# A change to a kernel

A Trainium2 kernel in Tile. Each change is traced through the code before it is run; then its result is given, and at the end why.

## The inputs

From the reference program:

~~~python
D_MODEL = 2048
BATCH = 1
SEQ = 256
DEPTH = 1
N_BRANCH = 4
BRANCH_W = 512
ML_HEADS = 4
ML_DQK = 64
ML_DV = 128
ML_CHUNK = 128
ML_CONV = 3
ATT_WINDOW = (128, 512, 2048)
ATT_DIL = (1, 4, 16)
ATT_NGROUP = 3
ATT_HEADS = 8
ATT_DH = 64
ATT_W = ATT_NGROUP * ATT_HEADS * ATT_DH
SG_CHUNK = 128
SG_GROUPS = 4
SG_DG = BRANCH_W // SG_GROUPS
POOL_WINDOWS = (2, 4, 8, 16)
POOL_DG = BRANCH_W // len(POOL_WINDOWS)
N_EGROUPS = 4
EXP_PER_GROUP = 8
N_EXPERTS = N_EGROUPS * EXP_PER_GROUP
TOP_K = 2
D_EXPERT = 512
MOE_BLOCK = 128
ALPHA = (2.0 * DEPTH) ** 0.25
BETA = (8.0 * DEPTH) ** -0.25
LN_EPS = 1e-5
NEG = -1e30
IN_SIZES = (ML_HEADS * ML_DQK, ML_HEADS * ML_DQK, ML_HEADS * ML_DV, ML_HEADS * ML_DV, 2 * 2 * ML_HEADS,
            ATT_W, ATT_W, ATT_W, BRANCH_W, BRANCH_W, BRANCH_W)
D_IN = sum(IN_SIZES)
IN_SPLITS = tuple(int(c) for c in np.cumsum(IN_SIZES)[:-1])
kernel_name = "hybrid_bidir_mlstm_dilattn_sgmlp_pool_hmoe"
_first_inputs = setup_inputs
~~~

The reference program's inputs, by name, type and shape:

~~~text
x: float32 [1, 256, 2048]
w_in: float32 [1, 2048, 7696]
ml_conv_w: float32 [1, 3, 512]
ml_gate_b: float32 [1, 2, 2, 4]
ml_norm_w: float32 [1, 512]
sg_ln_g: float32 [1, 512]
sg_ln_b: float32 [1, 512]
sg_w: float32 [1, 4, 128, 128]
sg_b: float32 [1, 4, 128]
pool_w: float32 [1, 4, 128, 128]
pool_scale: float32 [1, 512]
w_gate: float32 [1, 2048, 8192]
b_gate: float32 [1, 8192]
w_branch: float32 [1, 4, 512, 2048]
w_out: float32 [1, 2048, 2048]
ln1_g: float32 [1, 2048]
ln1_b: float32 [1, 2048]
w_router_group: float32 [1, 2048, 4]
b_router_group: float32 [1, 4]
w_router_expert: float32 [1, 2048, 32]
b_router_expert: float32 [1, 32]
w_exp_gate: float32 [1, 32, 2048, 512]
w_exp_up: float32 [1, 32, 2048, 512]
w_exp_down: float32 [1, 32, 512, 2048]
ln2_g: float32 [1, 2048]
ln2_b: float32 [1, 2048]
~~~

## The kernel

This version passes the check below. Parts that the changes do not touch are left out, as marked.

~~~python
from contextlib import ExitStack
import concourse.bass as bass
import concourse.tile as tile
from concourse import mybir
from concourse.bass import ds
from concourse.masks import make_identity
from concourse._compat import with_exitstack
F32 = mybir.dt.float32
F32R = mybir.dt.float32r
I32 = mybir.dt.int32
AF = mybir.ActivationFunctionType
OP = mybir.AluOpType
AX = mybir.AxisListType.X
PSUM = bass.MemoryType.PSUM
P = 128
T = 256
D = 2048
KT = D // P
NB = 4
NE = 32
CAP = 64
DE = 512
ALPHA = 2.0 ** 0.25
EPS = 1e-5
NEG = -1e30
# ... lines 26 to 31 stand in the diff
    V, S, G, PE = nc.vector, nc.scalar, nc.gpsimd, nc.tensor
# ... lines 33 to 41 stand in the diff
        return big.tile([P, 4096], dt, tag=tag, name=name)
    def sm(name):
# ... lines 44 to 49 stand in the diff
    G.memset(ones, 1.0)
    upper = glob.tile([P, P], F32, name="upper")
    G.memset(upper, 1.0)
    G.affine_select(upper, upper, pattern=[[1, P]], compare_op=OP.is_gt, fill=0.0, base=0, channel_multiplier=-1)
    rows = glob.tile([84, P], F32, name="rows")
    nc.sync.dma_start(rows[0:64], a["b_gate"].rearrange("(m p) -> m p", p=P))
    nc.sync.dma_start(rows[64:68], a["ml_norm_w"].rearrange("(m p) -> m p", p=P))
    nc.sync.dma_start(rows[68:72], a["pool_scale"].rearrange("(m p) -> m p", p=P))
    nc.sync.dma_start(rows[72:84], a["ml_conv_w"].rearrange("j (m p) -> (j m) p", p=P))
    cols = glob.tile([P, 84], F32, name="cols")
    pt = sm("pt_cols")
    PE.transpose(pt[:, :84], rows, ident[:84, :84])
    V.tensor_copy(cols, pt[:, :84])
    bgate = cols[:, 0:64]
    mlnw = cols[:, 64:68]
    plsc = cols[:, 68:72]
    convw = cols[:, 72:84]
    xh = big_tile("b1", F32R, "xh").rearrange("p (k t) -> p k t", k=KT)
    xl = big_tile("b2", F32R, "xl").rearrange("p (k t) -> p k t", k=KT)
# ... lines 69 to 75 stand in the diff
    def load_split(view, k0, c0, w):
        r = rawp.tile([P, KC, w], F32, tag="raw", name="wraw")
        nc.sync.dma_start(r, view[:, k0:k0 + KC, c0:c0 + w])
        h = splp.tile([P, KC, w], F32R, tag="hi", name="whi")
# ... lines 80 to 90 stand in the diff
                for k in range(KC):
                    kk = k0 + k
                    for i, (wt, x) in enumerate(((h, rh), (h, rl), (l, rh))):
                        PE.matmul(o, wt[:, k, b:b + P], x[:, kk, :],
                                  start=(kk == 0 and i == 0 and (m % 2 == 0)), stop=(kk == nk - 1 and i == 2),
                                  skip_group_check=True)
        return (ps, ps5) if ps5 is not None else ps
    def dense_N(view, nk, c0, rh, rl):
        ps = acc2("ps_n")
        for k0 in range(0, nk, KC):
            h, l = load_split(view, k0, c0, 512)
            for th in range(2):
                o = ps[:, th * 512:(th + 1) * 512]
                for k in range(KC):
                    kk = k0 + k
                    t = slice(th * P, (th + 1) * P)
                    for i, (x, wt) in enumerate(((rh, h), (rh, l), (rl, h))):
                        PE.matmul(o, x[:, kk, t], wt[:, k, :], start=(kk == 0 and i == 0),
                                  stop=(kk == nk - 1 and i == 2))
        return ps
    win = a["w_in"].rearrange("(p k) c -> p k c", p=P)
    wgv = a["w_gate"].rearrange("(p k) c -> p k c", p=P)
# ... lines 113 to 119 stand in the diff
        qk = m5[:, 1032:2056].rearrange("p (m t) -> p m t", m=4)
        vaug = m5[:, 2056:3088].rearrange("p (s h d) -> p s h d", s=2, h=4)
        so = m6[:, 0:1024].rearrange("p (m t) -> p m t", m=4)
# ... lines 123 to 129 stand in the diff
            V.tensor_scalar(qk[:, m], qkp[:, m, 0:256], convw[:, m:m + 1], None, op0=OP.mult)
            for j in (1, 2):
                V.scalar_tensor_tensor(qk[:, m], qkp[:, m, j:j + 256], convw[:, 4 * j + m:4 * j + m + 1], qk[:, m],
                                       op0=OP.mult, op1=OP.add)
        S.activation(m5[:, 1032:2056], m5[:, 1032:2056], AF.Silu)
        V.tensor_scalar(m5[:, 1032:1544], m5[:, 1032:1544], 0.125, None, op0=OP.mult)
        ps = dense_N(win, KT, MV, xh, xl)
        V.memset(vaug[:, :, :, 128:129], 1.0)
        for s in range(2):
            S.activation(vaug[:, s, :, 0:128], ps[:, s * 512:(s + 1) * 512].rearrange("p (h d) -> p h d", h=4), AF.Copy)
        ps, ps5 = dense_T(win, KT, MO, (0, 128, 256, 384, 400), xh, xl, w=528)
        S.activation(m6[:, 0:1024], ps, AF.Sigmoid)
        gs = mix.tile([P, T], F32, name="gs")
        V.tensor_copy(gs[96:128], ps5[96:128, :T])
        NR = 64
        rt = lambda n: mix.tile([NR, T], F32, tag=n, name=n)
        zi, zf = rt("zi"), rt("zf")
        gb = mix.tile([NR, 2], F32, name="gb")
        for t in (zi, zf, gb):
            G.memset(t, 0.0)
        for d in range(2):
            for j, z in enumerate((zi, zf)):
                nc.gpsimd.dma_start(z[32 * d:32 * d + 4], gs[112 + 8 * d + 4 * j:116 + 8 * d + 4 * j])
                nc.gpsimd.dma_start(gb[32 * d:32 * d + 4, j:j + 1], a["ml_gate_b"][d, j].rearrange("(h o) -> h o", o=1))
        V.tensor_scalar(zi, zi, gb[:, 0:1], None, op0=OP.add)
        V.tensor_scalar(zf, zf, gb[:, 1:2], None, op0=OP.add)
        e, w, y, den = rt("e"), rt("w"), rt("y"), rt("den")
        V.scalar_tensor_tensor(e, zf, -1.0, zf, op0=OP.mult, op1=OP.max)
        S.activation(e, e, AF.Exp, scale=-1.0)
        V.tensor_scalar(w, e, 1.0, None, op0=OP.add)
        S.activation(y, w, AF.Ln)
        V.tensor_scalar(w, w, 1.0, None, op0=OP.subtract)
        V.tensor_scalar(den, w, 0.0, None, op0=OP.is_equal)
        V.tensor_tensor(w, w, den, op=OP.add)
        V.tensor_tensor(y, y, den, op=OP.add)
        V.reciprocal(w, w)
        V.tensor_tensor(y, y, w, op=OP.mult)
        V.tensor_tensor(y, y, e, op=OP.mult)
        lf = den
        V.scalar_tensor_tensor(lf, zf, 0.0, y, op0=OP.min, op1=OP.subtract)
        fl2, zi2 = rt("fl2"), rt("zi2")
        for dst, src in ((fl2, lf), (zi2, zi)):
            V.tensor_copy(dst[0:32], src[0:32])
            V.tensor_copy(dst[32:64], src[32:64, ::-1])
        on = rt("on")
        G.memset(on, 1.0)
        bc = rt("w")
        V.tensor_tensor_scan(bc, on, fl2, 0.0, op0=OP.mult, op1=OP.add)
        aa = zi2
        V.tensor_tensor(aa, zi2, bc, op=OP.subtract)
        mm = rt("y")
        V.tensor_tensor_scan(mm, aa, aa, 0.0, op0=OP.max, op1=OP.max)
        flr = rt("e")
        V.tensor_tensor(flr, bc, mm, op=OP.add)
        S.activation(flr, flr, AF.Exp, scale=-1.0)
        arow, nmrow, frow = rt("zi"), rt("zf"), rt("den")
        for dst, src, sc in ((arow, aa, 1.0), (nmrow, mm, -1.0), (frow, flr, 1.0)):
            V.tensor_scalar(dst[0:32], src[0:32], sc, None, op0=OP.mult)
# ... lines 188 to 190 left out
        for dst, src in ((acol, arow), (fcol, frow)):
            pt = sm("pt_rows")
# ... lines 193 to 195 left out
        stat = mix.tile([P, 8, 6], F32, name="stat")
        mv = mix.tile([P, 8, 2], F32, name="mv")
        for h in range(4):
            pr = slice(64 * (h % 2), 64 * (h % 2) + 64)
# ... lines 200 to 205 left out
            for d in range(2):
# ... lines 207 to 209 left out
                pT = {}
# ... lines 211 to 222 left out
                for t in range(2):
                    src = [s for s in range(2) if (s <= t if d == 0 else s >= t)]
# ... lines 225 to 242 left out
        epsc = glob.tile([P, 1], F32, name="epsc")
# ... lines 244 to 247 left out
        for h in range(4):
            pt = sm("pt_h")
# ... lines 250 to 258 left out
        ps = dense_T(win, KT, SU, (0, 128, 256, 384), xh, xl)
# ... lines 260 to 265 left out
        bsb = mix.tile([P, 512], F32, name="bsb")
        for dst, nm in ((lng, "sg_ln_g"), (lnb, "sg_ln_b"), (bsb, "sg_b")):
            r = mix.tile([1, 512], F32, tag="brow", name="brow")
            nc.gpsimd.dma_start(r, a[nm].rearrange("(o c) -> o c", o=1))
            G.partition_broadcast(dst, r)
        ps = dense_N(win, KT, SV, xh, xl)
        v = m6[:, 3072:4096].rearrange("p (s c) -> p s c", s=2)
        S.activation(m6[:, 3072:4096], ps, AF.Gelu_apprx_tanh)
        sstat = mix.tile([P, 2, 6], F32, name="sstat")
        smv = mix.tile([P, 2, 2], F32, name="smv")
        srs = mix.tile([P, 2], F32, name="srs")
        for c in range(2):
            V.bn_stats(sstat[:, c], v[:, c])
            V.bn_aggr(smv[:, c], sstat[:, c])
        S.activation(srs, smv[:, :, 1], AF.Sqrt, bias=epsc)
        V.reciprocal(srs, srs)
        for c in range(2):
            V.tensor_scalar(v[:, c], v[:, c], smv[:, c, 0:1], srs[:, c:c + 1], op0=OP.subtract, op1=OP.mult)
            V.tensor_tensor(v[:, c], v[:, c], lng, op=OP.mult)
            V.tensor_tensor(v[:, c], v[:, c], lnb, op=OP.add)
        for g in range(4):
            pm = sm("ps_mix")
            for c in range(2):
                PE.matmul(pm[:, c * P:(c + 1) * P], v[:, c, g * P:(g + 1) * P], sgw[:, g], start=True, stop=True)
            yt = mix.tile([P, T], F32, tag="yt", name="yt", bufs=2)
            for c in range(2):
                V.tensor_tensor(yt[:, c * P:(c + 1) * P], pm[:, c * P:(c + 1) * P], bsb[:, g * P:(g + 1) * P], op=OP.add)
            V.tensor_tensor(yt, yt, u[:, g], op=OP.mult)
            split(yh[:, 2, g], yl[:, 2, g], yt)
        pw = mix.tile([P, 4, P], F32, name="pw")
        nc.gpsimd.dma_start(pw, a["pool_w"].rearrange("g c d -> c g d"))
        ti = mix.tile([P, T], F32, name="ti")
        G.iota(ti, pattern=[[1, T]], base=0, channel_multiplier=0, allow_small_or_imprecise_dtypes=True)
        pp = mix.tile([P, 4, 272], F32, name="pp")
        G.memset(pp, 0.0)
        ps = dense_T(win, KT, PP, (0, 128, 256, 384), xh, xl)
        S.activation(pp[:, :, 8:264], ps.rearrange("p (m t) -> p m t", m=4), AF.Copy)
        for g in range(4):
            h = 1 << g
            cnt = mix.tile([P, T], F32, tag="cnt", name="cnt", bufs=2)
            ct = mix.tile([P, T], F32, tag="ct", name="ct", bufs=2)
            V.tensor_scalar(cnt, ti, float(h), float(T), op0=OP.add, op1=OP.min)
            V.tensor_scalar(ct, ti, float(h), 0.0, op0=OP.subtract, op1=OP.max)
            V.tensor_tensor(cnt, cnt, ct, op=OP.subtract)
            V.reciprocal(cnt, cnt)
            src, n = pp[:, g], 272
            w = 1
            while w < 2 * h:
                n -= w
                nx = mix.tile([P, 272], F32, tag="win", name="win", bufs=2)
                V.tensor_tensor(nx[:, :n], src[:, :n], src[:, w:w + n], op=OP.add)
                src, w = nx, 2 * w
            dd = mix.tile([P, T], F32, tag="dd", name="dd", bufs=2)
            V.tensor_tensor(dd, src[:, 8 - h:8 - h + T], cnt, op=OP.mult)
            V.tensor_tensor(dd, dd, pp[:, g, 8:264], op=OP.subtract)
            po = sm("ps_pool")
            PE.matmul(po[:, :T], pw[:, g], dd, start=True, stop=True)
# ... lines 323 to 329 stand in the diff
        jrow = att.tile([P, T], F32, name="jrow")
        G.iota(jrow.rearrange(perm_o, **pk), pattern=[[1, 4], [4, 4], [16, 16]], base=0, channel_multiplier=0,
               allow_small_or_imprecise_dtypes=True)
        nd = att.tile([P, 2, 512], F32, name="nd")
        pt = sm("pt_j")
        for s in range(2):
            PE.transpose(pt[:, s * P:(s + 1) * P], jrow[:, s * P:(s + 1) * P], ident)
        icol = att.tile([P, 2], F32, name="icol")
        for s in range(2):
            V.tensor_copy(icol[:, s:s + 1], pt[:, s * P:s * P + 1])
            dist = att.tile([P, T], F32, tag="dist", name="dist")
            V.tensor_scalar(dist, jrow, icol[:, s:s + 1], None, op0=OP.subtract)
            V.scalar_tensor_tensor(dist, dist, -1.0, dist, op0=OP.mult, op1=OP.max)
            V.tensor_scalar(nd[:, s, 0:T], dist, 64.0, NEG, op0=OP.is_gt, op1=OP.mult)
            V.scalar_tensor_tensor(nd[:, s, 0:T], dist, -1.0, nd[:, s, 0:T], op0=OP.mult, op1=OP.add)
            dint = att.tile([P, P], I32, tag="dint", name="dint")
            V.tensor_copy(dint, dist[:, s * P:(s + 1) * P])
            for g, msk in ((1, 3), (2, 15)):
                o = nd[:, s, T + P * (g - 1):T + P * g]
                dm = att.tile([P, P], I32, tag="dm", name="dm")
                V.tensor_scalar(dm, dint, msk, None, op0=OP.bitwise_and)
                dmf = att.tile([P, P], F32, tag="dmf", name="dmf")
                V.tensor_copy(dmf, dm)
                V.tensor_scalar(o, dmf, 0.0, NEG, op0=OP.is_gt, op1=OP.mult)
                V.scalar_tensor_tensor(o, dist[:, s * P:(s + 1) * P], -(2.0 ** (-8.0 * g / 3.0)), o,
                                       op0=OP.mult, op1=OP.add)
        qa = big_tile("b5", F32, "qa").rearrange("p (m t) -> p m t", m=16)
        ka = big_tile("b6", F32, "ka").rearrange("p (m t) -> p m t", m=16)
        va = att.tile([P, 3, 2, 512], F32, name="va")
        for g in range(3):
            ps = dense_T(win, KT, AV + 512 * g, (0, 128, 256, 384), xh, xl)
            vT = att.tile([P, 4, T], F32, tag="vT", name="vT")
            for m in range(4):
                S.activation(vT[:, m].rearrange(perm_o, **pk), ps[:, m * T:(m + 1) * T].rearrange(perm_i, **pk), AF.Copy)
            for s in range(2):
                pt = sm("pt_v")
                for m in range(4):
                    PE.transpose(pt[:, m * P:(m + 1) * P], vT[:, m, s * P:(s + 1) * P], ident)
                S.activation(va[:, g, s], pt, AF.Copy)
            ps = dense_T(win, KT, AK + 512 * g, (0, 128, 256, 384), xh, xl)
            for m in range(4):
                V.tensor_copy(ka[:, 4 * g + m].rearrange(perm_o, **pk), ps[:, m * T:(m + 1) * T].rearrange(perm_i, **pk))
            ps = dense_T(win, KT, AQ + 512 * g, (0, 128, 256, 384), xh, xl)
            for m in range(4):
                S.activation(qa[:, 4 * g + m].rearrange(perm_o, **pk), ps[:, m * T:(m + 1) * T].rearrange(perm_i, **pk),
                             AF.Copy, scale=0.125)
        for hp in range(4):
            pso = sm("ps_o")
            for h in (2 * hp, 2 * hp + 1):
                pr = slice(64 * (h % 2), 64 * (h % 2) + 64)
                for s in range(2):
                    own = slice(s * P, (s + 1) * P)
                    pss = sm("ps_att")
                    for g, (o, n) in enumerate(((0, T), (T, P), (T + P, P))):
                        PE.matmul(pss[:, o:o + n], qa[pr, 4 * g + hp, own], ka[pr, 4 * g + hp, slice(0, T) if g == 0 else own],
                                  start=True, stop=True)
                    sc = att.tile([P, 512], F32, tag="sc", name="sc", bufs=2)
                    V.scalar_tensor_tensor(sc, nd[:, s], 2.0 ** (-(h + 1) / 3.0), pss, op0=OP.mult, op1=OP.add)
                    st = att.tile([P, 4], F32, tag="st", name="st", bufs=4)
                    V.tensor_reduce(st[:, 0:1], sc, axis=AX, op=OP.max, negate=True)
                    S.activation(sc, sc, AF.Exp, bias=st[:, 0:1], accum_out=st[:, 1:2])
                    V.reciprocal(st[:, 2:3], st[:, 1:2])
                    V.tensor_scalar(sc, sc, st[:, 2:3], None, op0=OP.mult)
                    ptp = sm("pt_p")
                    for b in range(4):
                        PE.transpose(ptp[:, b * P:(b + 1) * P], sc[:, b * P:(b + 1) * P], ident)
                    pT = att.tile([P, 512], F32, tag="pT", name="pT", bufs=2)
                    S.activation(pT, ptp, AF.Copy)
                    for b, (g, kt) in enumerate(((0, 0), (0, 1), (1, s), (2, s))):
                        PE.matmul(pso[pr, own], va[:, g, kt, 64 * h:64 * h + 64], pT[:, b * P:(b + 1) * P],
                                  start=(b == 0), stop=(b == 3))
            yt = att.tile([P, T], F32, tag="yta", name="yta", bufs=2)
            V.tensor_copy(yt.rearrange(perm_i, **pk), pso[:, :T].rearrange(perm_o, **pk))
            split(yh[:, 1, hp], yl[:, 1, hp], yt)
        mh = big_tile("b5", F32R, "mh").rearrange("p (k t) -> p k t", k=KT)
        ml = big_tile("b6", F32R, "ml").rearrange("p (k t) -> p k t", k=KT)
        for db in range(4):
            mer = att.tile([P, 4 * T], F32, tag="mer", name="mer", bufs=2)
            for i, n in enumerate((0, 2, 3, 1)):
                ps = dense_T(wgv, KT, n * D + 512 * db, (0, 128, 256, 384), xh, xl)
                sig = att.tile([P, 4 * T], F32, tag="sig", name="sig", bufs=2)
                for m in range(4):
                    e = n * 16 + db * 4 + m
                    S.activation(sig[:, m * T:(m + 1) * T], ps[:, m * T:(m + 1) * T], AF.Sigmoid, bias=bgate[:, e:e + 1])
                wb = a["w_branch"][n].rearrange("(k p) c -> p k c", p=P)
                ps = dense_T(wb, 4, 512 * db, (0, 128, 256, 384), yh[:, n], yl[:, n])
                if i == 0:
                    V.tensor_tensor(mer, sig, ps, op=OP.mult)
                else:
# ... lines 419 to 446 stand in the diff
            o = x1[:, s, 512 * c:512 * (c + 1)]
            V.scalar_tensor_tensor(o, xn[:, s, 512 * c:512 * (c + 1)], ALPHA, ps[:, 512 * s:512 * (s + 1)],
# ... lines 449 to 478 stand in the diff
    pt = sm("pt_lg")
    for s in range(2):
        PE.transpose(pt[:, s * 36:(s + 1) * 36], lgT[:, s * P:(s + 1) * P], ident[:36, :36])
    V.tensor_copy(lg.rearrange("p s c -> p (s c)"), pt[:, :72])
    i8 = rt.tile([P, 8], F32, name="i8")
    G.iota(i8, pattern=[[1, 8]], base=0, channel_multiplier=0, allow_small_or_imprecise_dtypes=True)
    r1 = lambda n: rt.tile([P, 2, 1], F32, name=n)
    def bc(t, n):
        return t.to_broadcast([P, 2, n])
    def first_max(src, n, nm):
        mx = r1("mx" + nm)
        V.tensor_reduce(mx, src, axis=AX, op=OP.max)
        eq = rt.tile([P, 2, n], F32, name="eq" + nm)
        V.tensor_tensor(eq, src, bc(mx, n), op=OP.is_equal)
        iv = i8[:, None, :n].to_broadcast([P, 2, n])
        V.scalar_tensor_tensor(eq, eq, -64.0, iv, op0=OP.mult, op1=OP.add)
        ix = r1("ix" + nm)
        V.tensor_reduce(ix, eq, axis=AX, op=OP.min)
        V.tensor_scalar(ix, ix, 64.0, None, op0=OP.add)
        oh = rt.tile([P, 2, n], F32, name="oh" + nm)
        V.tensor_tensor(oh, iv, bc(ix, n), op=OP.is_equal)
        return oh, mx
    goh, gmx = first_max(lg[:, :, 0:4], 4, "g")
    pe4 = rt.tile([P, 2, 4], F32, name="pe4")
    V.tensor_tensor(pe4, lg[:, :, 0:4], bc(gmx, 4), op=OP.subtract)
    S.activation(pe4, pe4, AF.Exp)
    psel = r1("psel")
    V.tensor_reduce(psel, pe4, axis=AX, op=OP.add)
    V.reciprocal(psel, psel)
    le4 = rt.tile([P, 2, 4, 8], F32, name="le4")
    for s in range(2):
        V.tensor_tensor(le4[:, s], lg[:, s, 4:36].rearrange("p (g e) -> p g e", g=4),
                        goh[:, s, :, None].to_broadcast([P, 4, 8]), op=OP.mult)
    le = rt.tile([P, 2, 8], F32, name="le")
    V.tensor_reduce(le, le4.rearrange("p s g e -> p s e g"), axis=AX, op=OP.add)
    oh1, mx1 = first_max(le, 8, "a")
    le2 = rt.tile([P, 2, 8], F32, name="le2")
    V.scalar_tensor_tensor(le2, oh1, NEG, le, op0=OP.mult, op1=OP.add)
    oh2, mx2 = first_max(le2, 8, "b")
    ex, w1s, w2s = r1("ex"), r1("w1s"), r1("w2s")
    V.tensor_tensor(ex, mx2, mx1, op=OP.subtract)
    S.activation(ex, ex, AF.Exp)
    V.tensor_scalar(w1s, ex, 1.0, None, op0=OP.add)
    V.reciprocal(w1s, w1s)
    V.tensor_tensor(w2s, ex, w1s, op=OP.mult)
    V.tensor_tensor(w1s, w1s, psel, op=OP.mult)
    V.tensor_tensor(w2s, w2s, psel, op=OP.mult)
    ohs = rt.tile([P, 2, 8], F32, name="ohs")
    V.tensor_tensor(ohs, oh1, oh2, op=OP.add)
    V.tensor_tensor(oh1, oh1, bc(w1s, 8), op=OP.mult)
    V.tensor_tensor(oh2, oh2, bc(w2s, 8), op=OP.mult)
    V.tensor_tensor(oh1, oh1, oh2, op=OP.add)
    asg = rt.tile([P, 2, NE], F32, name="asg")
    wts = rt.tile([P, 2, NE], F32, name="wts")
    for dst, src in ((asg, ohs), (wts, oh1)):
        for s in range(2):
            V.tensor_tensor(dst[:, s].rearrange("p (g e) -> p g e", g=4), goh[:, s, :, None].to_broadcast([P, 4, 8]),
                            src[:, s, None, :].to_broadcast([P, 4, 8]), op=OP.mult)
    pp_ = sm("ps_pos")
    PE.matmul(pp_[:, 0:32], upper, asg[:, 0], start=True, stop=True)
    PE.matmul(pp_[:, 32:64], ones, asg[:, 0], start=True, stop=False)
    PE.matmul(pp_[:, 32:64], upper, asg[:, 1], start=False, stop=True)
    PE.matmul(pp_[:, 64:96], ones, asg[:, 0], start=True, stop=False)
    PE.matmul(pp_[:, 64:96], ones, asg[:, 1], start=False, stop=True)
    pos = rt.tile([P, 2, NE], F32, name="pos")
    V.scalar_tensor_tensor(pos.rearrange("p s e -> p (s e)"), pp_[:, 0:64], 1.0, asg.rearrange("p s e -> p (s e)"),
                           op0=OP.add, op1=OP.mult)
    V.tensor_scalar(pos, pos, 1.0, None, op0=OP.subtract)
    cnt = rt.tile([1, NE + 1], I32, name="cnt")
    V.tensor_copy(cnt[:, 0:NE], pp_[0:1, 64:96])
# ... lines 549 to 628 stand in the diff
        V.tensor_copy(pcol[:, 1, :, None], wts[:, :, ds(e, 1)])
        oh = ex_p.tile([P, 2, CAP], F32, tag="oh", name="oh_l", bufs=2)
        ow = ex_p.tile([P, 2, CAP], F32, tag="ow", name="ow_l", bufs=2)
# ... lines 632 to 638 stand in the diff
                for s in range(2):
                    PE.matmul(pd[:, j * CAP:(j + 1) * CAP], x1k[:, s, k + j], oh[:, s], start=(s == 0), stop=(s == 1))
            V.tensor_copy(xe[:, k:k + 8].rearrange("p k c -> p (k c)"), pd)
        gu = acc2("gu_l")
        for wv, o0 in ((w1v, 0), (w3v, 512)):
            for k0 in range(0, KT, 2):
                wt = ring.tile([P, 1024], F32, tag="er", name="er_l")
                nc.sync.dma_start(wt, wv[ds(e, 1), :, k0 * DE:(k0 + 2) * DE].rearrange("e p f -> (e p) f"))
# ... lines 647 to 660 stand in the diff
            PE.transpose(pt[:CAP, s * P:(s + 1) * P], ow[:, s], ident)
        cb = ex_p.tile([P, 2 * P], F32, tag="cb", name="cb_l", bufs=2)
        V.tensor_copy(cb[:CAP], pt[:CAP, :2 * P])
        for hf in range(2):
            py = acc2("py_l")
            for k in range(4):
                wt = ring.tile([P, 1024], F32, tag="er", name="er_l")
                nc.sync.dma_start(wt, w2v[ds(e, 1), :, k, hf * 1024:(hf + 1) * 1024].rearrange("e p c -> (e p) c"))
# ... lines 669 to 675 stand in the diff
                    pc = sm("ps_cl")
# ... lines 677 to 694 stand in the diff
def _layout(inputs):
    import numpy as _np
    arr = {n: _np.asarray(inputs[n])[0] for n in _SAME}
    arr["sg_b"] = arr["sg_b"].reshape(-1)
    x = _np.asarray(inputs["x"])[0]
    arr["x"] = x
    arr["xT"] = x.T
    arr["sg_wT"] = _np.asarray(inputs["sg_w"])[0].transpose(2, 0, 1)
    return {n: _np.ascontiguousarray(v) for n, v in arr.items()}
def kernel(**inputs):
    import numpy as _np
    import concourse.bacc as _bacc
    import concourse.tile as _tile
    from concourse import mybir as _mybir
    from concourse.bass_utils import run_bass_kernel_spmd as _run
    nc = _bacc.Bacc("TRN2", target_bir_lowering=False, num_devices=1)
    arrays, args = {}, {}
    for name, v in _layout(inputs).items():
        arrays[f"in_{name}_dram"] = v
        args[name] = nc.dram_tensor(f"in_{name}_dram", v.shape, _mybir.dt.from_np(v.dtype), kind="ExternalInput").ap()
    out = nc.dram_tensor("out_0_dram", (T, D), F32, kind="ExternalOutput").ap()
# ... lines 716 to 718 left out
    return r.results[0]["out_0_dram"].reshape(1, T, D)
~~~

## The check

Each version is built for the chip and then run in the instruction-level simulator with its race detector on. The run must end, and the outputs must be finite and agree with the reference within bounds. A version can fail by a data race, a semaphore race, a deadlock, NaN or inf, wrong values, a read of memory that it has not written, or a refusal by the build. The simulator fills memory that was never written with NaN and refuses most reads of bytes that still belong to an earlier tile. Tile gives a tile its slot at its first write; tiles of one tag take their slots in the order in which the code first writes them, while other ready work may be reordered; a deadlock over slots is found when the kernel is built.

## Change 1, to the kernel above

~~~diff
--- before.py
+++ after.py
@@ -26,6 +26,7 @@
 MQ, MV, MO, AQ, AK, AV, SU, SV, PP = 0, 512, 1024, 1552, 3088, 4624, 6160, 6672, 7184
 KC = 2
 RAWN, SPLN = 8, 3
+RING, LATE = 30, 8
 @with_exitstack
 def kernel_body(ctx: ExitStack, tc: tile.TileContext, a, out):
     nc = tc.nc
@@ -33,9 +34,10 @@
     def pool(name, bufs=1, **kw):
         return ctx.enter_context(tc.tile_pool(name=name, bufs=bufs, **kw))
     glob = pool("glob")
-    rawp = pool("rawp", RAWN)
-    splp = pool("splp", SPLN)
-    big = pool("big")
+    dense = ctx.enter_context(ExitStack())
+    big = dense.enter_context(tc.tile_pool(name="big", bufs=1))
+    rawp = dense.enter_context(tc.tile_pool(name="rawp", bufs=RAWN))
+    splp = dense.enter_context(tc.tile_pool(name="splp", bufs=SPLN))
     pacc = pool("pacc", 2, space=PSUM)
     psm = pool("psm", 4, space=PSUM)
     def big_tile(tag, dt, name):
@@ -44,6 +46,9 @@
         return psm.tile([P, 512], F32, tag="sm", name=name)
     def acc2(name):
         return pacc.tile([P, 1024], F32, tag="acc", name=name)
+    wr = glob.tile([P, KT, 36], F32, name="wr")
+    nc.gpsimd.dma_start(wr[:, :, 0:4], a["w_router_group"].rearrange("(k p) c -> p k c", p=P))
+    nc.gpsimd.dma_start(wr[:, :, 4:36], a["w_router_expert"].rearrange("(k p) c -> p k c", p=P))
     ident = glob.tile([P, P], F32, name="ident")
     make_identity(nc, ident)
     ones = glob.tile([P, P], F32, name="ones")
@@ -69,7 +74,7 @@
     def split(hi, lo, src):
         S.activation(hi, src, AF.Copy)
         V.tensor_tensor(lo, src, hi.bitcast(F32), op=OP.subtract)
-    for c in range(4):
+    def load_x(c):
         r = rawp.tile([P, 4, T], F32, tag="raw", name="xraw")
         nc.sync.dma_start(r, a["xT"].rearrange("(p k) t -> p k t", p=P)[:, 4 * c:4 * c + 4])
         split(xh[:, 4 * c:4 * c + 4], xl[:, 4 * c:4 * c + 4], r)
@@ -80,11 +85,13 @@
         l = splp.tile([P, KC, w], F32R, tag="lo", name="wlo")
         split(h, l, r)
         return h, l
-    def dense_T(view, nk, c0, blocks, rh, rl, w=512):
+    def dense_T(view, nk, c0, blocks, rh, rl, w=512, first=False):
         tiles = []
         ps = acc2("ps_t")
         ps5 = sm("ps_t5") if len(blocks) > 4 else None
         for k0 in range(0, nk, KC):
+            if first and k0 % 4 == 0:
+                load_x(k0 // 4)
             h, l = load_split(view, k0, c0, w)
             for m, b in enumerate(blocks):
                 o = ps[:, m * T:(m + 1) * T] if m < 4 else ps5[:, :T]
@@ -113,7 +120,7 @@
     wov = a["w_out"].rearrange("(k p) c -> p k c", p=P)
     yh = big_tile("b3", F32R, "yh").rearrange("p (n k t) -> p n k t", n=NB, k=4)
     yl = big_tile("b4", F32R, "yl").rearrange("p (n k t) -> p n k t", n=NB, k=4)
-    with tc.tile_pool(name="mix", bufs=1) as mix:
+    with tc.tile_pool(name="mix", bufs=1, side="right") as mix:
         m5 = big_tile("b5", F32, "m5")
         m6 = big_tile("b6", F32, "m6")
         qkp = m5[:, 0:1032].rearrange("p (m t) -> p m t", m=4)
@@ -123,7 +130,7 @@
         hh = m6[:, 1024:2048].rearrange("p (s c) -> p s c", s=2)
         V.memset(qkp[:, :, 0:1], 0.0)
         V.memset(qkp[:, :, 257:258], 0.0)
-        ps = dense_T(win, KT, MQ, (0, 128, 256, 384), xh, xl)
+        ps = dense_T(win, KT, MQ, (0, 128, 256, 384), xh, xl, first=True)
         for m in range(4):
             S.activation(qkp[:, m, 1:257], ps[:, m * T:(m + 1) * T], AF.Copy)
         for m in range(4):
@@ -323,7 +330,7 @@
             yt = mix.tile([P, T], F32, tag="yt", name="yt", bufs=2)
             V.tensor_scalar(yt, po[:, :T], plsc[:, g:g + 1], None, op0=OP.mult)
             split(yh[:, 3, g], yl[:, 3, g], yt)
-    with tc.tile_pool(name="att", bufs=1, reuse_waits="tile") as att:
+    with tc.tile_pool(name="att", bufs=1, side="right", reuse_waits="tile") as att:
         perm_o = "p (c b a) -> p c b a"
         perm_i = "p (a b c) -> p c b a"
         pk = dict(c=4, b=4)
@@ -419,28 +426,25 @@
                     V.tensor_tensor(sig, sig, ps, op=OP.mult)
                     V.tensor_tensor(mer, mer, sig, op=OP.add)
             split(mh[:, 4 * db:4 * db + 4], ml[:, 4 * db:4 * db + 4], mer.rearrange("p (k t) -> p k t", k=4))
+    x1p = pool("x1p", side="right", reuse_waits="tile")
+    x1 = x1p.tile([P, 2, D], F32, name="x1")
     xn = big_tile("b1", F32, "xn").rearrange("p (s c) -> p s c", s=2)
-    x1 = big_tile("b2", F32, "x1").rearrange("p (s c) -> p s c", s=2)
-    def ln_rows(nm, tag, stage):
-        dst = big_tile(tag, F32, nm)
-        r = big_tile(stage, F32, nm + "row")
-        for j, k in enumerate("gb"):
-            nc.gpsimd.dma_start(r[0:1, j * D:(j + 1) * D], a[nm + "_" + k].rearrange("(o c) -> o c", o=1))
-        G.partition_broadcast(dst, r[0:1])
-        return dst[:, 0:D], dst[:, D:2 * D]
-    g1, b1 = ln_rows("ln1", "b3", "b4")
+    gb = big_tile("b3", F32, "ln1gb")
+    gbr = big_tile("b4", F32, "ln1row")
+    for j, k in enumerate("gb"):
+        nc.gpsimd.dma_start(gbr[0:1, j * D:(j + 1) * D], a["ln1_" + k].rearrange("(o c) -> o c", o=1))
+    G.partition_broadcast(gb, gbr[0:1])
     for s in range(2):
         nc.gpsimd.dma_start(xn[:, s], a["x"][s * P:(s + 1) * P])
     stat = glob.tile([P, 2, 4, 6], F32, name="lstat")
-    def ln_apply(s, src, dst, g, b, nm):
+    def ln_stats(s):
         mv = glob.tile([P, 2], F32, tag="lmv", name="lmv", bufs=2)
-        rs = glob.tile([P, 1], F32, tag="lrs", name="lrs", bufs=2)
+        rs = glob.tile([P, 2], F32, tag="lrs", name="lrs", bufs=2)
         V.bn_aggr(mv, stat[:, s])
-        S.activation(rs, mv[:, 1:2], AF.Sqrt, bias=epsc)
-        V.reciprocal(rs, rs)
-        V.tensor_scalar(src, src, mv[:, 0:1], rs, op0=OP.subtract, op1=OP.mult)
-        V.tensor_tensor(src, src, g, op=OP.mult)
-        V.tensor_tensor(dst, src, b, op=OP.add)
+        S.activation(rs[:, 0:1], mv[:, 1:2], AF.Sqrt, bias=epsc)
+        V.reciprocal(rs[:, 0:1], rs[:, 0:1])
+        V.scalar_tensor_tensor(rs[:, 1:2], mv[:, 0:1], -1.0, rs[:, 0:1], op0=OP.mult, op1=OP.mult)
+        return mv, rs
     for c in range(4):
         ps = dense_N(wov, KT, 512 * c, mh, ml)
         for s in range(2):
@@ -449,30 +453,33 @@
                                    op0=OP.mult, op1=OP.add)
             V.bn_stats(stat[:, s, c], o)
     for s in range(2):
-        ln_apply(s, x1[:, s], x1[:, s], g1, b1, "1")
-    x1T = big_tile("b3", F32, "x1T").rearrange("p (k t) -> p k t", k=KT)
-    acc = big_tile("b4", F32, "acc").rearrange("p (s c) -> p s c", s=2)
-    G.tensor_scalar(acc.rearrange("p s c -> p (s c)"), x1.rearrange("p s c -> p (s c)"), ALPHA, None, op0=OP.mult)
+        mv, rs = ln_stats(s)
+        for c in range(4):
+            cc = slice(512 * c, 512 * (c + 1))
+            o = x1[:, s, cc]
+            S.activation(o, o, AF.Identity, bias=rs[:, 1:2], scale=rs[:, 0:1])
+            V.tensor_tensor(o, o, gb[:, cc], op=OP.mult)
+            (G if c % 2 else V).tensor_tensor(o, o, gb[:, D + 512 * c:D + 512 * (c + 1)], op=OP.add)
+    dense.close()
+    ring = pool("ring", RING, reuse_waits="tile")
+    ex_p = pool("ex", 1, reuse_waits="tile")
+    rt = pool("rt", 1, reuse_waits="tile")
+    acc = ex_p.tile([P, 2, D], F32, name="acc")
     x1k = x1.rearrange("p s (q k) -> p s k q", k=KT)
-    for k in range(0, KT, 2):
-        pt = sm("pt_x1")
-        for j in range(2):
-            for s in range(2):
-                PE.transpose(pt[:, (2 * j + s) * P:(2 * j + s + 1) * P], x1k[:, s, k + j], ident)
-        S.activation(x1T[:, k:k + 2].rearrange("p k t -> p (k t)"), pt, AF.Copy)
-    rt = pool("rt", 1)
-    wrs = rt.tile([P, KT * 36], F32, name="wrs")
-    nc.gpsimd.dma_start(wrs[:, 0:64], a["w_router_group"].rearrange("(p k) c -> p (k c)", p=P))
-    nc.gpsimd.dma_start(wrs[:, 64:576], a["w_router_expert"].rearrange("(p k) c -> p (k c)", p=P))
-    wr = rt.tile([P, KT, 36], F32, name="wr")
-    G.tensor_copy(wr[:, :, 0:4], wrs[:, 0:64].rearrange("p (k c) -> p k c", k=KT))
-    G.tensor_copy(wr[:, :, 4:36], wrs[:, 64:576].rearrange("p (k c) -> p k c", k=KT))
     rb = rt.tile([36, 1], F32, name="rb")
     nc.gpsimd.dma_start(rb[0:4], a["b_router_group"].rearrange("(c o) -> c o", o=1))
     nc.gpsimd.dma_start(rb[4:36], a["b_router_expert"].rearrange("(c o) -> c o", o=1))
     pl = sm("ps_lg")
-    for k in range(KT):
-        PE.matmul(pl[:36, :T], wr[:, k], x1T[:, k], start=(k == 0), stop=(k == KT - 1))
+    for s in range(2):
+        for k0 in range(0, KT, 4):
+            pt = sm("pt_x1")
+            for j in range(4):
+                PE.transpose(pt[:, j * P:(j + 1) * P], x1[:, s, (k0 + j) * P:(k0 + j + 1) * P], ident)
+            xt = rt.tile([P, 512], F32, tag="x1T", name="x1T", bufs=2)
+            S.activation(xt, pt, AF.Copy)
+            for j in range(4):
+                PE.matmul(pl[:36, s * P:(s + 1) * P], wr[:, k0 + j], xt[:, j * P:(j + 1) * P],
+                          start=(k0 + j == 0), stop=(k0 + j == KT - 1))
     lgT = rt.tile([36, T], F32, name="lgT")
     V.tensor_scalar(lgT, pl[:36, :T], rb, None, op0=OP.add)
     lg = rt.tile([P, 2, 36], F32, name="lg")
@@ -549,80 +556,13 @@
     V.tensor_reduce(cnt[:, NE:NE + 1], pp_[0:1, 64:96], axis=AX, op=OP.max)
     i64 = rt.tile([P, CAP], F32, name="i64")
     G.iota(i64, pattern=[[1, CAP]], base=0, channel_multiplier=0, allow_small_or_imprecise_dtypes=True)
-    g2, b2 = ln_rows("ln2", "b3", "b1")
-    ring = pool("ring", 5)
-    ex_p = pool("ex", 1)
-    nload = [0]
     def eload(src):
-        i = nload[0]
-        nload[0] += 1
-        if i % 2:
-            t = rawp.tile([P, 1024], F32, tag="raw", name="eraw")
-        else:
-            t = ring.tile([P, 1024], F32, tag="er", name="er")
+        t = ring.tile([P, 1024], F32, tag="er", name="er")
         nc.sync.dma_start(t, src)
         return t
     w1v = a["w_exp_gate"].rearrange("e (p k) f -> e p (k f)", p=P)
     w3v = a["w_exp_up"].rearrange("e (p k) f -> e p (k f)", p=P)
     w2v = a["w_exp_down"].rearrange("e (p k) c -> e p k c", p=P)
-    GE = 4
-    for g in range(NE // GE):
-        oh = ex_p.tile([P, 2, GE, CAP], F32, tag="oh", name="oh", bufs=2)
-        ow = ex_p.tile([P, 2, GE, CAP], F32, tag="ow", name="ow", bufs=2)
-        eg = slice(GE * g, GE * g + GE)
-        for s in range(2):
-            V.tensor_tensor(oh[:, s], i64[:, None, :].to_broadcast([P, GE, CAP]),
-                            pos[:, s, eg, None].to_broadcast([P, GE, CAP]), op=OP.is_equal)
-            V.tensor_tensor(ow[:, s], oh[:, s], wts[:, s, eg, None].to_broadcast([P, GE, CAP]), op=OP.mult)
-        xe = big_tile("b5" if g % 2 == 0 else "b6", F32, "xe").rearrange("p (k e c) -> p k e c", k=KT, e=GE)
-        for k in range(0, KT, 2):
-            pd = sm("ps_d")
-            for j in range(2):
-                for s in range(2):
-                    PE.matmul(pd[:, j * 256:(j + 1) * 256], x1k[:, s, k + j], oh[:, s].rearrange("p e c -> p (e c)"),
-                              start=(s == 0), stop=(s == 1))
-            (S.activation if k % 4 else lambda o, i, f: V.tensor_copy(o, i))(
-                xe[:, k:k + 2].rearrange("p k e c -> p (k e c)"), pd, AF.Copy)
-        for pr in range(GE // 2):
-            e0 = GE * g + 2 * pr
-            gu = acc2("gu")
-            for wv, o0 in ((w1v, 0), (w3v, 512)):
-                for k0 in range(0, KT, 2):
-                    wt = [eload(wv[e0 + j][:, k0 * DE:(k0 + 2) * DE]) for j in range(2)]
-                    for k in range(2):
-                        for j in range(2):
-                            PE.matmul(gu[64 * j:64 * j + 64, o0:o0 + 512], xe[:, k0 + k, 2 * pr + j],
-                                      wt[j][:, k * DE:(k + 1) * DE], start=(k0 + k == 0), stop=(k0 + k == KT - 1))
-            hs = ex_p.tile([P, DE], F32, tag="hs", name="hs", bufs=2)
-            S.activation(hs, gu[:, 0:512], AF.Silu)
-            V.tensor_tensor(hs, hs, gu[:, 512:1024], op=OP.mult)
-            hsk = hs.rearrange("p (f k) -> p k f", k=4)
-            pt = sm("pt_hs")
-            for k in range(4):
-                PE.transpose(pt[:, k * P:(k + 1) * P], hsk[:, k], ident)
-            hT = ex_p.tile([P, 4, P], F32, tag="hT", name="hT", bufs=2)
-            S.activation(hT.rearrange("p k c -> p (k c)"), pt, AF.Copy)
-            pt = sm("pt_ow")
-            for s in range(2):
-                PE.transpose(pt[:, s * P:(s + 1) * P], ow[:, s, 2 * pr:2 * pr + 2].rearrange("p e c -> p (e c)"), ident)
-            cb = ex_p.tile([P, 2 * P], F32, tag="cb", name="cb", bufs=2)
-            V.tensor_copy(cb, pt[:, :2 * P])
-            for hf in range(2):
-                py = acc2("py")
-                for k in range(4):
-                    wt = [eload(w2v[e0 + j][:, k, hf * 1024:(hf + 1) * 1024]) for j in range(2)]
-                    for c in range(2):
-                        for j in range(2):
-                            PE.matmul(py[64 * j:64 * j + 64, c * 512:(c + 1) * 512], hT[:, k, 64 * j:64 * j + 64],
-                                      wt[j][:, c * 512:(c + 1) * 512], start=(k == 0), stop=(k == 3))
-                ys = ex_p.tile([P, 1024], F32, tag="ys", name="ys", bufs=1)
-                S.activation(ys, py, AF.Copy)
-                for s in range(2):
-                    for c in range(2):
-                        pc = sm("ps_c")
-                        PE.matmul(pc, cb[:, s * P:(s + 1) * P], ys[:, c * 512:(c + 1) * 512], start=True, stop=True)
-                        o = acc[:, s, hf * 1024 + c * 512:hf * 1024 + (c + 1) * 512]
-                        V.tensor_tensor(o, o, pc, op=OP.add)
     def late_block(e, b):
         pcol = ex_p.tile([P, 2, 2], F32, tag="pcol", name="pcol")
         V.tensor_scalar(pcol[:, 0, :, None], pos[:, :, ds(e, 1)], float(b * CAP), None, op0=OP.subtract)
@@ -632,7 +572,7 @@
         for s in range(2):
             V.tensor_scalar(oh[:, s], i64, pcol[:, 0, s:s + 1], None, op0=OP.is_equal)
             V.tensor_scalar(ow[:, s], oh[:, s], pcol[:, 1, s:s + 1], None, op0=OP.mult)
-        xe = big_tile("b5", F32, "xe_l")[:, 0:KT * CAP].rearrange("p (k c) -> p k c", k=KT)
+        xe = ex_p.tile([P, KT, CAP], F32, tag="xe", name="xe_l", bufs=2)
         for k in range(0, KT, 8):
             pd = sm("ps_dl")
             for j in range(8):
@@ -647,14 +587,14 @@
                 for k in range(2):
                     PE.matmul(gu[:CAP, o0:o0 + 512], xe[:, k0 + k], wt[:, k * DE:(k + 1) * DE],
                               start=(k0 + k == 0), stop=(k0 + k == KT - 1))
-        hs = ex_p.tile([P, DE], F32, tag="hs", name="hs_l", bufs=2)
+        hs = ex_p.tile([P, DE], F32, tag="hs", name="hs_l")
         S.activation(hs[:CAP], gu[:CAP, 0:512], AF.Silu)
         V.tensor_tensor(hs[:CAP], hs[:CAP], gu[:CAP, 512:1024], op=OP.mult)
         hsk = hs[:CAP].rearrange("p (f k) -> p k f", k=4)
         pt = sm("pt_l")
         for k in range(4):
             PE.transpose(pt[:, k * CAP:(k + 1) * CAP], hsk[:, k], ident[:CAP, :CAP])
-        hT = ex_p.tile([P, 4, CAP], F32, tag="hT", name="hT_l", bufs=2)
+        hT = ex_p.tile([P, 4, CAP], F32, tag="hT", name="hT_l")
         V.tensor_copy(hT.rearrange("p k c -> p (k c)"), pt[:, :4 * CAP])
         pt = sm("pt_l2")
         for s in range(2):
@@ -669,7 +609,7 @@
                 for c in range(2):
                     PE.matmul(py[:CAP, c * 512:(c + 1) * 512], hT[:, k], wt[:, c * 512:(c + 1) * 512],
                               start=(k == 0), stop=(k == 3))
-            ys = ex_p.tile([P, 1024], F32, tag="ys", name="ys_l")
+            ys = ex_p.tile([P, 1024], F32, tag="ys", name="ys_l", bufs=2)
             V.tensor_copy(ys[:CAP], py[:CAP])
             for s in range(2):
                 for c in range(2):
@@ -677,18 +617,103 @@
                     PE.matmul(pc, cb[:CAP, s * P:(s + 1) * P], ys[:CAP, c * 512:(c + 1) * 512], start=True, stop=True)
                     o = acc[:, s, hf * 1024 + c * 512:hf * 1024 + (c + 1) * 512]
                     V.tensor_tensor(o, o, pc, op=OP.add)
-    most = nc.values_load(cnt[0:1, NE:NE + 1], min_val=0, max_val=T)
-    with tc.If(most > CAP):
-        with tc.For_i(0, NE) as e:
-            n = nc.values_load(cnt[0:1, ds(e, 1)], min_val=0, max_val=T)
-            for b in range(1, T // CAP):
-                with tc.If(n > b * CAP):
-                    late_block(e, b)
+    def dispatch(p):
+        oh = ex_p.tile([P, 2, 2, CAP], F32, tag="oh", name="oh", bufs=2)
+        ow = ex_p.tile([P, 2, 2, CAP], F32, tag="ow", name="ow", bufs=2)
+        eg = slice(2 * p, 2 * p + 2)
+        for s in range(2):
+            V.tensor_tensor(oh[:, s], i64[:, None, :].to_broadcast([P, 2, CAP]),
+                            pos[:, s, eg, None].to_broadcast([P, 2, CAP]), op=OP.is_equal)
+        xe = ex_p.tile([P, KT, 2, CAP], F32, tag="xe", name="xe", bufs=2)
+        for k in range(0, KT, 4):
+            pd = sm("ps_d")
+            for j in range(4):
+                for s in range(2):
+                    PE.matmul(pd[:, j * P:(j + 1) * P], x1k[:, s, k + j], oh[:, s].rearrange("p e c -> p (e c)"),
+                              start=(s == 0), stop=(s == 1))
+            (S.activation if k % 8 else lambda o, i, f: V.tensor_copy(o, i))(
+                xe[:, k:k + 4].rearrange("p k e c -> p (k e c)"), pd, AF.Copy)
+        for s in range(2):
+            V.tensor_tensor(ow[:, s], oh[:, s], wts[:, s, eg, None].to_broadcast([P, 2, CAP]), op=OP.mult)
+        return xe, ow
+    def gate_up(p, xe):
+        gu = acc2("gu")
+        for wv, o0 in ((w1v, 0), (w3v, 512)):
+            for k0 in range(0, KT, 2):
+                wt = [eload(wv[2 * p + j][:, k0 * DE:(k0 + 2) * DE]) for j in range(2)]
+                for k in range(2):
+                    for j in range(2):
+                        PE.matmul(gu[64 * j:64 * j + 64, o0:o0 + 512], xe[:, k0 + k, j],
+                                  wt[j][:, k * DE:(k + 1) * DE], start=(k0 + k == 0), stop=(k0 + k == KT - 1))
+        hs = ex_p.tile([P, DE], F32, tag="hs", name="hs")
+        S.activation(hs, gu[:, 0:512], AF.Silu)
+        V.tensor_tensor(hs, hs, gu[:, 512:1024], op=OP.mult)
+        return hs
+    def down(p, hs, ow, last):
+        hsk = hs.rearrange("p (f k) -> p k f", k=4)
+        pt = sm("pt_hs")
+        for k in range(4):
+            PE.transpose(pt[:, k * P:(k + 1) * P], hsk[:, k], ident)
+        hT = ex_p.tile([P, 4, P], F32, tag="hT", name="hT")
+        S.activation(hT.rearrange("p k c -> p (k c)"), pt, AF.Copy)
+        pt = sm("pt_ow")
+        for s in range(2):
+            PE.transpose(pt[:, s * P:(s + 1) * P], ow[:, s].rearrange("p e c -> p (e c)"), ident)
+        cb = ex_p.tile([P, 2 * P], F32, tag="cb", name="cb", bufs=2)
+        V.tensor_copy(cb, pt[:, :2 * P])
+        for hf in range(2):
+            py = acc2("py")
+            for k in range(4):
+                wt = [eload(w2v[2 * p + j][:, k, hf * 1024:(hf + 1) * 1024]) for j in range(2)]
+                for c in range(2):
+                    for j in range(2):
+                        PE.matmul(py[64 * j:64 * j + 64, c * 512:(c + 1) * 512], hT[:, k, 64 * j:64 * j + 64],
+                                  wt[j][:, c * 512:(c + 1) * 512], start=(k == 0), stop=(k == 3))
+            ys = ex_p.tile([P, 1024], F32, tag="ys", name="ys", bufs=2)
+            S.activation(ys[:, 0:512], py[:, 0:512], AF.Copy)
+            V.tensor_copy(ys[:, 512:1024], py[:, 512:1024])
+            for s in range(2):
+                for c in range(2):
+                    pc = sm("ps_c")
+                    PE.matmul(pc, cb[:, s * P:(s + 1) * P], ys[:, c * 512:(c + 1) * 512], start=True, stop=True)
+                    o = acc[:, s, hf * 1024 + c * 512:hf * 1024 + (c + 1) * 512]
+                    V.tensor_tensor(o, o, pc, op=OP.add)
+                    if last:
+                        V.bn_stats(stat[:, s, 2 * hf + c], o)
+    NP = NE // 2
+    nxt = dispatch(0)
+    G.tensor_scalar(acc.rearrange("p s c -> p (s c)"), x1.rearrange("p s c -> p (s c)"), ALPHA, None, op0=OP.mult)
+    for p in range(NP):
+        xe, ow = nxt
+        if p == LATE:
+            most = nc.values_load(cnt[0:1, NE:NE + 1], min_val=0, max_val=T)
+            with tc.If(most > CAP):
+                with tc.For_i(0, NE) as e:
+                    n = nc.values_load(cnt[0:1, ds(e, 1)], min_val=0, max_val=T)
+                    for b in range(1, T // CAP):
+                        with tc.If(n > b * CAP):
+                            late_block(e, b)
+        hs = gate_up(p, xe)
+        if p + 1 < NP:
+            nxt = dispatch(p + 1)
+        down(p, hs, ow, p == NP - 1)
+    gb2 = []
+    for nm in ("ln2_g", "ln2_b"):
+        t = ex_p.tile([P, D], F32, tag="xe", name=nm, bufs=2)
+        for c in range(2):
+            r = ring.tile([P, 1024], F32, tag="er", name="lnrow")
+            nc.gpsimd.dma_start(r[0:1], a[nm][c * 1024:(c + 1) * 1024].rearrange("(o c) -> o c", o=1))
+            G.partition_broadcast(t[:, c * 1024:(c + 1) * 1024], r[0:1])
+        gb2.append(t)
     for s in range(2):
+        mv, rs = ln_stats(s)
         for c in range(4):
-            V.bn_stats(stat[:, s, c], acc[:, s, 512 * c:512 * (c + 1)])
-        ln_apply(s, acc[:, s], acc[:, s], g2, b2, "2")
-        nc.sync.dma_start(out[s * P:(s + 1) * P], acc[:, s])
+            cc = slice(512 * c, 512 * (c + 1))
+            o = acc[:, s, cc]
+            V.scalar_tensor_tensor(o, o, mv[:, 0:1], gb2[0][:, cc], op0=OP.subtract, op1=OP.mult)
+            V.scalar_tensor_tensor(o, o, rs[:, 0:1], gb2[1][:, cc], op0=OP.mult, op1=OP.add)
+            if c % 2:
+                nc.sync.dma_start(out[s * P:(s + 1) * P, 512 * (c - 1):512 * (c + 1)], acc[:, s, 512 * (c - 1):512 * (c + 1)])
 _SAME = ["w_in", "ml_conv_w", "ml_gate_b", "ml_norm_w", "sg_ln_g", "sg_ln_b", "sg_b", "pool_w", "pool_scale", "w_gate",
          "b_gate", "w_branch", "w_out", "ln1_g", "ln1_b", "w_router_group", "b_router_group", "w_router_expert",
          "b_router_expert", "w_exp_gate", "w_exp_up", "w_exp_down", "ln2_g", "ln2_b"]
~~~

### Trace

1. Hunks in order.
- `RING, LATE = 30, 8`: new constants.
- `big`, `rawp`, `splp` move into the `dense` stack, closed mid-kernel.
- `wr` moves to `glob`, loaded with `(k p)` rows.
- The x load becomes `load_x(c)`, called in `dense_T` when `first`; tag "raw".
- `mix`, `att` and the new `x1p` take `side="right"`; `x1` leaves "b2".
- LN1: `gb` on "b3", `gbr` on "b4"; `ln_stats` returns `mv, rs`; applied by ScalarE, VectorE, GpSimd.
- After `dense.close()`: `ring` (30 slots), `ex`, `rt`, `acc`.
- Router: transposes in groups of 4, two groups in `pl`.
- The main expert loop becomes `dispatch`, `gate_up`, `down`; `late_block` takes tag "xe" from `ex_p`, with `bufs` changed on "hs", "hT", "ys".
- The late `If` moves inside the loop at `p == 8`.
- LN2: `gb2` on "xe", rows on "er", stores of 1024 columns.

2. Is x written before the first dense read? `k0 % 4 == 0` at k0 = 0, 4, 8, 12 gives `load_x(0..3)`, which writes `xh[:, 4c:4c+4]`. The chunk at k0 = 2 reads kk = 2, 3 (c = 0); k0 = 14 reads 14, 15 (c = 3, traced at k0 = 12). The first call carries `first=True`. Each "raw" tile is consumed by its own `split`, so the eight slots turn over.

3. Pool order. `dense.close()` releases `splp`, `rawp`, `big` in reverse order of opening. `pacc` and `psm` opened later but are PSUM; `x1p` is on the right side. On the left side only `glob` lies beneath. Does anything in `big` get read after the close? `gb`, `xn`, `mh`, `ml` are last used above it; `xe_l` now comes from `ex_p`, and `eload` no longer names `rawp`. The new pools carry `reuse_waits="tile"`, the option `att` already uses over `mix`; its definition is not printed.

4. Space in the dense phase. `x1p` adds 2×2048×4 = 16 KiB after `att` has closed. `va` alone held 3×2×512×4 = 12 KiB and `sig` 8 KiB, so this stays under the `att` peak. `wr` adds 16×36×4 = 2304 B throughout; part of `mix` is left out, so that total cannot be formed.

5. Space in the expert phase, per partition. `ring` 30×4096 = 122880. `ex`: acc 16384, xe 2×8192 = 16384, oh 2048, ow 2048, hs 2048, hT 2048, cb 2048, ys 8192, pcol about 32; 51232. `x1` 16384. `rt`: x1T 4096, lgT 1024, small tiles about 2700; about 7800. `glob`: wr 2304, ident, ones, upper, rows 2048, cols 336, stat 192, small ones; about 5100. Sum about 203400 against about 212992 usable (208 KiB), some 9 KiB spare.

6. Router layout. The transpose of `x1[:, s, (k0+j)*P:(k0+j+1)*P]` puts feature k·128+p on partition p. `wr` from `"(k p) c -> p k c"` holds row k·128+p at `[p, k]`. They match. The DMA runs are 4 and 32 floats, 2048 descriptors each.

7. Does `start` of the s = 1 group damage s = 0 in `pl`? The Trainium skill, PSUM — Partial Sum Buffer, states that a first matmul clears the written-bits of the bank but not the data, and that matmuls complete in program order. The s = 0 group ends at `k0 + j == 15` before s = 1 starts, so columns 0:128 keep their sums. `pl` holds one "sm" slot and the eight `pt` tiles use the other three.

8. LN1 arithmetic. `rs[:,1] = -mean·rstd`; the Identity activation gives `x·rstd - mean·rstd`. The gain is `gb[:, cc]` and the bias `gb[:, D+512c:]`, matching j = 0 "g", j = 1 "b". The GpSimd add has only SBUF operands, all starting at partition 0.

9. `dispatch` and `down` indices. `oh[:, s]` is 2×64 = 128 columns; `pd` has four 128-column blocks with groups run one after another; `xe[:, k:k+4]` is 512 wide. `x1k` keeps `(q k)`, matching `w1v`'s `(p k)`. `gu[64j:64j+64]` puts the two experts on different quadrants. `ys` halves read `py` banks 0 and 1 from ScalarE and VectorE: separate banks. `acc` is written by the `G.tensor_scalar` before `down(0)`. At p = 15 `bn_stats` fills `stat[:, s, 0..3]` from `2*hf + c` after each last add.

10. Slots in the plain loop. Trip p: `xe(p)` is read only in `gate_up(p)`; `dispatch(p+1)` takes the other slot. `ow(p)` lives until `down(p)`, and `ow(p+1)` is the second slot. `hs(p)` with one slot is read by `down(p)` before `hs(p+1)` is written. In "acc", `gu(p)` is freed by the `hs` ops, then `py` twice: two slots suffice.

11. Does the `If` at p = 8 find its slots? It is scheduled as a unit. Live across it: `xe(8)` and `ow(8)` from `dispatch(8)`, one slot each of two. `xe(7)`, `oh(8)`, `ow(7)`, `hs(7)`, `hT(7)`, `cb(7)`, `ys` and the PSUM tiles have all their readers traced before the block. Inside, `late_block` needs one "xe" and one "ow" at a time: `xe_l` of b = 1 is last read by the `gu_l` matmuls, `ow_l` by the `pt_l2` transposes, both within their own inner `If`, so b = 2 and 3 reuse the one free slot.

12. Could later work take that free slot first? `xe(9)` is written after `xe_l` in the code, and tiles of one tag are first written in code order. The same rule holds the "er" loads of `gate_up(8)` behind the `er_l` tiles, so prefetch cannot fill the ring ahead of the block. No cycle appears. `late_block` adds into `acc`, already initialised, and p = 8 precedes the last-trip `bn_stats`. `cnt` is written before `dispatch(0)`.

13. LN2. `gb2[0]` needs a slot freed by `xe(14)`, `gb2[1]` the one freed by `xe(15)` after `gate_up(15)`; each is 2048×4 = 8192 B, the tag size. Both are written before their readers. `r[0:1]` is fully written by its DMA before `partition_broadcast`. The two ops give `(o - mean)·g·rstd + b`, the same value. Stores at c = 1, 3 cover columns 0:1024 and 1024:2048 for each s, disjoint in `out`. "lmv" and "lrs" keep `bufs=2`, two live at most.

14. Weighing. No certain fault was found. Possible ones, by order met: a space refusal in the `mix` phase from `wr`, whose total is not formable; a refusal or slot deadlock at the `If` inside the pipeline; an unordered first write into bytes freed by `dense.close()`. The riskiest new access is `xe_l` on tag "xe" while `xe(8)` is live, closed by `bufs=2` on `xe = ex_p.tile([P, KT, CAP], F32, tag="xe", name="xe_l", bufs=2)`. The forecast is that it passes.

Verdict before the run: it passes the check (chance of passing: 66 in 100).

### Result

The version was refused by the build.

~~~text
ValueError: Not enough space for pool "att" with 49.65625 kb per partition, max_allocated=0 in MemoryType.SB. There was 49.15625 kb per partition left
  Pool allocated at kernel.py:333
  line 742, in kernel: kernel_body(tc, args, out)
~~~

## Trying a fix

The message says that pool `att` needs 49.65625 KiB per partition and 49.15625 KiB is left, a shortfall of 0.5 KiB. While `att` is open, `glob`, `big`, `rawp` and `splp` are open too. The change put `wr` into `glob`: 16×36×4 = 2304 B, or 2.25 KiB. Without it 51.40625 KiB would be left, 1.75 KiB more than `att` needs, so that line alone overdraws the space. The wider `rs` is likely absorbed by padding. Step 4 checked `x1p` against the `att` peak but not `wr` beside it. The repair has to keep 0.5 KiB out of memory while `att` is open. `wr` is first read by the router matmuls, so it can live in `x1p`, opened after `att` closes and kept across `dense.close()`, with layout and early load before LN1 preserved.

~~~diff
--- before.py
+++ after.py
@@ -47,7 +47,4 @@
     def acc2(name):
         return pacc.tile([P, 1024], F32, tag="acc", name=name)
-    wr = glob.tile([P, KT, 36], F32, name="wr")
-    nc.gpsimd.dma_start(wr[:, :, 0:4], a["w_router_group"].rearrange("(k p) c -> p k c", p=P))
-    nc.gpsimd.dma_start(wr[:, :, 4:36], a["w_router_expert"].rearrange("(k p) c -> p k c", p=P))
     ident = glob.tile([P, P], F32, name="ident")
     make_identity(nc, ident)
@@ -429,4 +426,7 @@
     x1p = pool("x1p", side="right", reuse_waits="tile")
     x1 = x1p.tile([P, 2, D], F32, name="x1")
+    wr = x1p.tile([P, KT, 36], F32, name="wr")
+    nc.gpsimd.dma_start(wr[:, :, 0:4], a["w_router_group"].rearrange("(k p) c -> p k c", p=P))
+    nc.gpsimd.dma_start(wr[:, :, 4:36], a["w_router_expert"].rearrange("(k p) c -> p k c", p=P))
     xn = big_tile("b1", F32, "xn").rearrange("p (s c) -> p s c", s=2)
     gb = big_tile("b3", F32, "ln1gb")
~~~

The `att` pool then finds 51.40625 KiB for its 49.65625 KiB. `x1p` grows to 18.25 KiB, far below what `att` held, and the expert phase keeps its total, some 9 KiB under the limit. The new risk is the `wr` DMA into bytes that `att` freed, which Tile has to order under `reuse_waits="tile"`. The `If` at `p == LATE` and the reuse after `dense.close()` were hidden by the refusal and remain the larger doubt. Chance of passing: 77 in 100.

The patched version deadlocked.

~~~text
DeadlockException: Deadlock detected!
Tile ow_l_12810 (needed by I-12778, BassTileConditionalBlock from kernel.py::690) is waiting for a slot of tag 'ow' of pool 'ex' (bufs=2); only 1 of that tag's slots is held (by ow_12610), but this control-flow block can't start until as many are free as its body uses.
If the tiles on a line above must be live at the same time, raise bufs= for their tag or give some of them another tag.
  line 741, in kernel: with _tile.TileContext(nc) as tc:
~~~

### A second try, on top of the first

The space refusal is gone, so the first cause held; the hidden slot fault of the `If` now shows. The block needs `ow_l` on tag `ow` of pool `ex` with `bufs=2`. One slot is held by `ow_12610`, which by the code is `ow(8)`: `dispatch(8)` runs in trip 7, and `down(8)` reads it after the block. The block starts only when as many slots are free as its body uses, and its three `late_block` calls evidently claim both. So `ow(8)` waits for the block and the block for `ow(8)`. `xe(8)`, read by `gate_up(8)`, holds tag `xe` likewise; step 11 counted one free slot as enough. A repair must leave both slots of both tags free. Dispatching trip `LATE` after the block does that without added space; separate tags would cost more bytes.

~~~diff
--- before.py
+++ after.py
@@ -685,5 +685,4 @@
     G.tensor_scalar(acc.rearrange("p s c -> p (s c)"), x1.rearrange("p s c -> p (s c)"), ALPHA, None, op0=OP.mult)
     for p in range(NP):
-        xe, ow = nxt
         if p == LATE:
             most = nc.values_load(cnt[0:1, NE:NE + 1], min_val=0, max_val=T)
@@ -694,6 +693,8 @@
                         with tc.If(n > b * CAP):
                             late_block(e, b)
+            nxt = dispatch(p)
+        xe, ow = nxt
         hs = gate_up(p, xe)
-        if p + 1 < NP:
+        if p + 1 < NP and p + 1 != LATE:
             nxt = dispatch(p + 1)
         down(p, hs, ow, p == NP - 1)
~~~

Every tile of trip 7 on a tag used in the block has its last reader traced before it, and trip 8 writes its first tiles after it, so no `xe`, `ow` or `er` slot stays held. Each trip is still dispatched once. No bytes are added. What remains is that the two refusals hid everything the simulator sees: reuse after `dense.close()`, `wr` in `x1p`, and the values. Chance of passing: 80 in 100.

The patched version passed the check.

The patched version passed, though it was not run on a chip. The patch cures both faults for the check. It gives up the early `wr` load, which now stands after the `att` phase, and the overlap of `dispatch(8)` with `down(7)`. "A repair must leave both slots of both tags free" is false: late tiles on tags of their own, which the same text names, would leave `xe(8)` and `ow(8)` out of the count.

## Why change 1 failed

The first rule comes from the first message: a pool must fit in what the pools open beside it leave. In the passing kernel `wr` stood in `rt`, opened after `att` had closed, so it took nothing from `att`.

The second rule comes from the second message: a control-flow block starts only when, for each tag whose tiles its body first writes, as many slots are free as its body uses. A tile written before the block keeps its slot for the whole block when its last reader has to come after the block, as with `xe(8)` and `ow(8)` here; other ready work may be reordered. That the body counts both `ow` slots, although only one `ow_l` is live at a time, is a reading of that message.

Before the change the late `If` came after the whole expert loop. Each expert tile had its last reader traced ahead of it, so none was held. Moving it between `dispatch(8)` and the readers of its tiles removed that protection.

On a chip. The build refuses this version, so no program exists and nothing reaches a chip.

The trace in hindsight. Step 4 went wrong: "`wr` adds 16×36×4 = 2304 B throughout; part of `mix` is left out, so that total cannot be formed." The sentence holds for `mix`. But the step used `att` only as a ceiling for `x1p`, and never compared `att` itself with the space that is left once `wr` is in `glob`.

Every tile of `att` is printed and they sum to 50848 B. Open beside it are `big` 6×16384 = 98304, `rawp` 8×4224 = 33792 (`w=528`), `splp` 6×4224 = 25344, and the printed `glob` tiles, 5056 with padding: 162496 B. Against the 212992 B that step 5 used, 50496 B remain, already below 50848; the message gives 160 B fewer still. Step 14 carried the slip on by placing the possible refusal "in the `mix` phase".

Step 11 went wrong too. It listed `xe(8)` and `ow(8)` as live across the block, yet let "b = 2 and 3 reuse the one free slot", counting the tiles live at one time instead of the slots that the block asks for before it starts. Step 12's "No cycle appears" is false for the same reason: it looked only at the order of first writes within a tag. Step 14 did name a "slot deadlock at the `If` inside the pipeline" as possible, but took `bufs=2` on `xe_l` as closing it.

To carry over. When a change moves a tile into a pool that stays open for the whole kernel, add up in bytes every later phase whose tiles are printed, including phases the diff barely touches, and compare each with what the open pools leave. When it moves a control-flow block into a pipelined loop, list for each tag whose tiles the block's body first writes the slots held across the block, and compare the rest with the slots that the block's body uses, which can be more than it has live at one time: here, by the reading above, both slots of the tag.
